# A change to a kernel

A Trainium2 kernel in Tile. Each change is traced through the code before it is run; then its result is given, and at the end why.

## The inputs

From the reference program:

~~~python
D_MODEL = 1024
BATCH = 1
SEQ = 256
DEPTH = 1
N_MIXERS = 2
MLSTM_HEADS = 4
MLSTM_DK = 128
MLSTM_DV = D_MODEL // MLSTM_HEADS
MLSTM_CHUNK = 128
QK_WIDTH = MLSTM_HEADS * MLSTM_DK
V_WIDTH = MLSTM_HEADS * MLSTM_DV
N_GATE_COLS = 4 * MLSTM_HEADS
MLSTM_IN_WIDTH = 2 * QK_WIDTH + 2 * V_WIDTH + N_GATE_COLS
FORGET_BIAS = 3.0
POOL_WINDOWS = (2, 4, 8, 16)
POOL_GROUPS = len(POOL_WINDOWS)
POOL_GROUP_WIDTH = D_MODEL // POOL_GROUPS
D_FF = 4 * D_MODEL
PLE_DIM = 256
N_MLSTM_LAYERS = (DEPTH + N_MIXERS - 1) // N_MIXERS
N_POOL_LAYERS = DEPTH // N_MIXERS
EPS = 1e-6
CHUNK = 64
Q_BLOCK = 128
FOX_HEADS = 8
FOX_HEAD_DIM = 64
FOX_WIDTH = FOX_HEADS * FOX_HEAD_DIM
RWKV_HEADS = 8
RWKV_HEAD_DIM = 64
RWKV_WIDTH = RWKV_HEADS * RWKV_HEAD_DIM
W_LORA = 64
A_LORA = 64
G_LORA = 128
GN_EPS = 64e-5
PEER_HEADS = 8
PEER_N_KEYS = 128
PEER_N_EXPERTS = PEER_N_KEYS * PEER_N_KEYS
PEER_HALF = 128
PEER_TOPK = 16
PEER_TOKEN_BLOCK = 128
DN_ALPHA = (2 * DEPTH) ** 0.25
LN_EPS = 1e-5
def setup_inputs(seed=0):
    out = dict(first_inputs(seed))
    for name, value in second_inputs(seed + 1).items():
        if name != "x":
            out[name + "_2"] = value
    return out
def setup_inputs(seed=0):
    import zlib
    import numpy as np
    out = dict(_drawn_inputs(seed))
    spreads = {}
    factors = {'norm_ple': 5.877,
     'ple_gate_b': 26.945,
     'fox_f_bias_2': 38.144,
     'rwkv_w2_2': 8.0,
     'rwkv_k_k_2': 37.732,
     'rwkv_k_a_2': 3.901,
     'rwkv_ln_g_2': 4.872,
     'rwkv_ln_b_2': 33.527,
     'ln1_b_2': 3.963,
     'ln2_b_2': 5.682}
    for name, (base, spread) in spreads.items():
        noise = np.random.default_rng([zlib.crc32(name.encode()), seed]).standard_normal(out[name].shape)
        drawn = base * np.exp(spread * noise) if base else spread * noise
        out[name] = __import__('jax').numpy.asarray(drawn.astype(out[name].dtype))
    for name, factor in factors.items():
        out[name] = (out[name] * factor).astype(out[name].dtype)
    return out
~~~

## The kernel

This version passes the check below. Parts that the changes do not touch are left out, as marked.

~~~python
import math
from contextlib import ExitStack
from itertools import chain
import concourse.bass as bass
import concourse.tile as tile
from concourse import mybir
from concourse._compat import with_exitstack
F = mybir.dt.float32
R = mybir.dt.float32r
BF = mybir.dt.bfloat16
I32 = mybir.dt.int32
U32 = mybir.dt.uint32
AF = mybir.ActivationFunctionType
OP = mybir.AluOpType
PSUM = bass.MemoryType.PSUM
S, D = 256, 1024
# ... lines 17 to 19 left out
def block_kernel(ctx: ExitStack, tc: tile.TileContext, I, out):
    nc = tc.nc
    V, A, T, G = nc.vector, nc.scalar, nc.tensor, nc.gpsimd
    fixed = ctx.enter_context(tc.tile_pool(name="fixed", bufs=1))
    xap = ctx.enter_context(tc.tile_pool(name="xap", bufs=1))
    wst, xts = ExitStack(), ExitStack()
    const = wst.enter_context(tc.tile_pool(name="const", bufs=1, side="right"))
    sm = wst.enter_context(tc.tile_pool(name="sm", bufs=4, side="right"))
    wraw = wst.enter_context(tc.tile_pool(name="wraw", bufs=4, side="right"))
    WF = 1056
    rings = [(wst.enter_context(tc.tile_pool(name="wsp", bufs=3, side="right")), WF)]
# ... lines 31 to 53 left out
    def cmp_const(nm, src, val, op, pool=const):
        t = pool.tile([128, 128], F, name=nm)
        V.tensor_scalar(t, src, float(val), None, op0=op)
        return t
    ident = fixed.tile([128, 128], F, name="ident")
    G.tensor_scalar(ident, jp, 0.0, None, op0=OP.is_equal)
# ... lines 60 to 63 left out
    for nm, n in (("norm_mlp", 8), ("norm_ple", 8), ("norm_final", 8),
                  ("mlstm_head_norm", 8), ("rwkv_mu_2", 14), ("rwkv_a0_2", 4),
                  ("rwkv_k_k_2", 4), ("rwkv_k_a_2", 4), ("rwkv_r_k_2", 4)):
# ... lines 67 to 74 left out
    def row_const(nm, src1d, n, pool=const, **kw):
        t = pool.tile([128, n], F, name=nm, **kw)
        G.dma_start(out=t, in_=bcast(src1d, n))
        return t
    man0 = ExitStack()
    man0.enter_context(tc.manual_schedule(engines=MAN | {mybir.EngineType.Activation}))
# ... lines 81 to 84 left out
        for _ in range(n):
# ... lines 86 to 103 left out
        V.tensor_scalar(t, v.bitcast(I32), 1, None, op0=OP.logical_shift_right)
# ... lines 105 to 129 left out
    def to_T(h, tbs, gain, tag="xt", nk=8, pool=xtp, cs=None, lazy=False, bank=pb):
        x1 = pool.tile([128, nk, S], R, tag=tag + "1", name=tag + "1")
        x2 = pool.tile([128, nk, S], R, tag=tag + "2", name=tag + "2")
# ... lines 133 to 162 left out
    def wload(W, k0, kn, pieces, eng=None, tags=("w1", "w2")):
# ... lines 164 to 167 left out
        w1, w2 = (ring.tile([128, width], R, tag=w, name="w") for w in tags)
# ... lines 169 to 174 left out
        A.activation(out=w1[:, :kn * cn], in_=raw[:, :kn * cn], func=AF.Copy)
# ... lines 176 to 179 left out
        T.matmul(o, lhsT=a1, rhs=b1, start=start, stop=False)
        T.matmul(o, lhsT=a1, rhs=b2, start=False, stop=False)
        T.matmul(o, lhsT=a2, rhs=b1, start=False, stop=stop)
    def gemm(W, pieces, xt, jobs, nk=8, pair=None, order=None):
        x1, x2 = xt
# ... lines 185 to 191 left out
        for n, k0 in enumerate(order):
            kn = min(kc, nk - k0)
            w1, w2 = wload(W, k0, kn, pieces)
            if pair is not None and n + 1 < len(order):
                pair(order[n + 1])
            for kk in range(kn):
                k = k0 + kk
                for n, (o, bank, t, a, b) in enumerate(jobs):
                    st = k == order[0] and first[bank] == n
# ... lines 201 to 240 left out
        A.activation(out=e, in_=ab, func=AF.Exp, scale=-1.0)
        l = sm.tile([128, n, m], F, tag="ls2", name="ls2", bufs=1)
        A.activation(out=l, in_=e, func=AF.Ln, bias=1.0)
        o = sm.tile([128, n, m], F, tag="ls3", name="ls3", bufs=1)
        V.scalar_tensor_tensor(o, src, 0.0, l, op0=OP.min, op1=OP.subtract)
# ... lines 246 to 249 left out
    mp = mx.enter_context(tc.tile_pool(name="mlstm", bufs=1))
    mw = mx.enter_context(tc.tile_pool(name="mlstm_w", bufs=2))
    gTp = pb()
    ops = [pa(), pa()]
    x1, x2, pair = to_T(x0, (0, 1), "norm_mix", lazy=True)
    xt = x1, x2
# ... lines 256 to 262 left out
    man0.close()
    rbc = row_bc(rstd, "rbc")
    vec_ps = pb()
    T.transpose(vec_ps[:, :128], vecs_raw, ident)
    V.tensor_copy(vecs, vec_ps[:, :128])
    gT = mp.tile([16, S], F, name="gT")
    A.activation(out=gT, in_=gTp[:16, :S], func=AF.Copy)
    gps = pb()
    for t in range(2):
        T.transpose(gps[:, t * 16:(t + 1) * 16], gT[:, t * 128:(t + 1) * 128], ident[:16, :16])
# ... lines 273 to 283 left out
    so = mp.tile([128, 2, D], F, name="so")
    for t in range(2):
        A.activation(out=so[:, t, 512:1024], in_=ops[t], func=AF.Sigmoid, scale=rstd[:, t:t + 1])
# ... lines 287 to 312 left out
    for t in range(2):
        o = grp[:8, t * 128:(t + 1) * 128]
        T.matmul(o, lhsT=gp[:, t, 0], rhs=ident, start=True, stop=False)
        T.matmul(o, lhsT=gp[:, 1 - t, 1], rhs=anti, start=False, stop=True)
# ... lines 317 to 327 left out
    for t in range(2):
        T.matmul(mps[:, t * 8:(t + 1) * 8], lhsT=mr[:, 128 + t * 128:256 + t * 128], rhs=ident[:8, :8],
# ... lines 330 to 338 left out
    A.activation(out=em, in_=em, func=AF.Exp, scale=-1.0)
# ... lines 340 to 346 left out
    for h in range(H):
# ... lines 348 to 351 left out
        for d in range(2):
            mb = pb()
            for t in range(2):
                col = mt[:, t, h:h + 1] if d == 0 else mt[:, 1 - t, 4 + h:5 + h]
                T.matmul(mb[:, t * 128:(t + 1) * 128], lhsT=col.to_broadcast([128, 128]),
                         rhs=ident if d == 0 else anti, start=True, stop=True)
# ... lines 358 to 366 left out
            A.activation(out=e, in_=e, func=AF.Exp, scale=-1.0)
            p = mp.tile([128, 384], F, name=f"pt{h}_{d}")
# ... lines 369 to 381 left out
    for c in range(2):
        ps = tok_gemm(w_in, 1024 + c * 512, xt)
        for t in range(2):
            A.activation(out=vt[:, t, 2 * c:2 * c + 2, 0:256], in_=ps[t].rearrange("p (h v) -> p h v", h=2),
                         func=AF.Copy, scale=rstd[:, t:t + 1])
    hh = mp.tile([128, 2, D], F, name="hh")
    hs = mp.tile([128, 8], F, name="hs")
    hv = mp.tile([128, 8], F, name="hv")
    def heads(t, h0):
        for h in (h0, h0 + 1):
# ... lines 392 to 403 left out
            A.activation(out=o, in_=nps[0][:, 0:256], func=AF.Copy, scale=rd[:, 0:1])
            V.scalar_tensor_tensor(o, nps[1][:, 0:256], rd[:, 1:2], o, op0=OP.mult, op1=OP.add)
            junk = jkp.tile([128, D], BF, tag="junk", name="junk")
            c = h // 2 * 4 + t * 2 + h % 2
            A.activation(out=junk[:, :256], in_=o, func=AF.Square, accum_out=hs[:, c:c + 1])
# ... lines 409 to 427 left out
    for t in range(2):
        A.activation(out=so[:, t, 0:512], in_=ps[t], func=AF.Sigmoid, scale=rstd[:, t:t + 1])
# ... lines 430 to 432 left out
    h1 = res.tile([128, 2, D], F, tag="h", name="h1")
    x1, x2, pair = to_T(h1, (0, 1), "norm_mlp", lazy=True, bank=pa)
    xt = x1, x2
    for c in range(2):
        ps = tok_gemm(I["mlstm_w_out"][0], c * 512, ht, order=(4, 6, 0, 2),
# ... lines 438 to 442 left out
    mx.close()
    rstd = rms_stats(h1)
    r2 = sm.tile([128, 2], F, tag="r2", name="r2", bufs=1)
    V.tensor_tensor(r2, rstd, rstd, op=OP.mult)
    with tc.tile_pool(name="mlp", bufs=2) as lp:
        acc = [[pa() for c in range(2)] for t in range(2)]
        def hidden(n0):
            p4 = feat_gemm(I["mlp_w1"][0], ((n0 * 128, 512),), xt, pb)
            s1 = lp.tile([128, 4, S], R, tag="s1", name="s1")
            s2 = lp.tile([128, 4, S], R, tag="s2", name="s2")
            for q in range(2):
# ... lines 454 to 458 left out
                o2 = s2[:, q * 2:q * 2 + 2].rearrange("p a b -> p (a b)")
                A.activation(out=o1, in_=sq, func=AF.Copy)
                V.tensor_tensor(o2, sq, o1.bitcast(F), op=OP.subtract)
            return s1, s2
# ... lines 463 to 488 left out
        T.transpose(ps[:, :128], l0, ident)
# ... lines 490 to 501 left out
        V.tensor_scalar(dec, dec, dmid, None, op0=OP.subtract)
        for n0 in range(0, 32, 4):
            s1, s2 = nxt
            if n0 < 28:
                nxt = hidden(n0 + 4)
            for k in range(4):
                w1, w2 = wload(I["mlp_w2"][0], n0 + k, 1, ((0, D),))
                for t in range(2):
                    ts = slice(t * 128, (t + 1) * 128)
                    for c in range(2):
                        cs = slice(c * 512, (c + 1) * 512)
                        mm3(acc[t][c], (s1[:, k, ts], s2[:, k, ts]), (w1[:, 0, cs], w2[:, 0, cs]),
                            n0 + k == 0, n0 + k == 31)
        h2 = res.tile([128, 2, D], F, tag="h", name="h2")
        for t in range(2):
            for c in range(2):
                V.scalar_tensor_tensor(h2[:, t, c * 512:(c + 1) * 512], acc[t][c], r2[:, t:t + 1],
                                       h1[:, t, c * 512:(c + 1) * 512], op0=OP.mult, op1=OP.add)
    ALPHA = 2.0 ** 0.25
    nf_bc = row_const("nf_bc", I["norm_final"], D, res, tag="row")
    xa = xap.tile([128, 2, D], F, name="xa")
    plx = ExitStack()
    lp = plx.enter_context(tc.tile_pool(name="ple", bufs=1))
    pr = lp.tile([128, 2, 256], F, name="pr")
    nc.sync.dma_start(out=pr, in_=row_major(I["p"][0, 0]))
    p1, p2 = to_T(pr, (0, 1), None, tag="pt", nk=2, pool=lp)
    pw = lp.tile([128, 2, D], F, name="pw")
    for c in range(2):
        ps = tok_gemm(I["ple_w"][0], c * 512, (p1, p2), nk=2, bank=pb)
        for t in range(2):
            A.activation(out=pw[:, t, c * 512:(c + 1) * 512], in_=ps[t], func=AF.Copy)
    xt = to_T(h2, (0, 1), "norm_ple", bank=pa)
    rstd = rms_stats(h2)
    fvx, wszx = ExitStack(), ExitStack()
    fv = fvx.enter_context(tc.tile_pool(name="fox_v", bufs=1, side="right"))
    vF = fv.tile([128, 2, 512], F, name="vF")
    rings[:] = rings * 3 + [(wszx.enter_context(tc.tile_pool(name="wsz", bufs=2, side="right")), D)] * 2
    turn[0] = 0
    h3 = res.tile([128, 2, D], F, tag="h", name="h3")
    Wg = I["ple_gate_w"][0]
    nfs = lp.tile([128, D], F, name="nfs")
    A.activation(out=nfs, in_=nf_bc, func=AF.Copy, scale=ALPHA * math.sqrt(D))
    ss = sm.tile([128, 2, 2], F, tag="ss4", name="ss4")
    def gated(t, c, ps):
# ... lines 546 to 549 left out
        A.activation(out=z, in_=z, func=AF.Sigmoid)
# ... lines 551 to 553 left out
        junk = jkp.tile([128, D], BF, tag="junk", name="junk")
        A.activation(out=junk[:, :512], in_=h3[:, t, cs], func=AF.Square, accum_out=ss[:, t, c:c + 1])
        yield
    def normed(t, ps):
        yield from gated(t, 1, ps)
        v = sm.tile([128, 1], F, tag="lnv", name="lnv")
        V.scalar_tensor_tensor(v, ss[:, t, 0:1], D * 1e-6, ss[:, t, 1:2], op0=OP.add, op1=OP.add)
# ... lines 561 to 566 left out
    for t, ps in enumerate(tok_gemm(Wg, 0, xt)):
        for _ in gated(t, 0, ps):
            pass
    man0 = ExitStack()
    man0.enter_context(tc.manual_schedule(engines=MAN))
    values_w, norms = [], []
    def norm_next(t, n=1):
        for _ in range(n):
            next(norms[t], None)
    def chained(t, ps):
        norms.append(normed(t, ps))
        if t == 0:
            values_w.append(wload(I["w_in_2"][0], 0, 2, ((1024, 512),)))
# ... lines 580 to 584 left out
    W2 = I["w_in_2"][0]
    x1, x2, pair = to_T(xa, (0, 1), None, cs=1.0 / ALPHA, lazy=True)
    xt = x1, x2
# ... lines 588 to 590 left out
    def values_load(m):
        if m:
            values_w.append(wload(W2, 2 * m, 2, ((1024, 512),), G if m < 3 else V))
        return values_w[m]
    def values(t, ps):
        A.activation(out=vF[:, t], in_=ps, func=AF.Copy)
# ... lines 597 to 601 left out
    man0.close()
    wszx.close()
    rings[:] = rings[:1]
    plx.close()
    b1.close()
    mid = ExitStack()
    m2 = mid.enter_context(tc.tile_pool(name="mid", bufs=1))
    yf1 = m2.tile([128, 4, S], R, name="yf1")
    yf2 = m2.tile([128, 4, S], R, name="yf2")
    yr = [[m2.tile([128, 4, 128], R, name=f"yr{t}{i}") for i in range(2)] for t in range(2)]
    sgp = mid.enter_context(tc.tile_pool(name="sgp", bufs=1))
    mixp = ExitStack()
    rp = mixp.enter_context(tc.tile_pool(name="rwkv", bufs=1))
    rwx = ExitStack()
    rw = rwx.enter_context(tc.tile_pool(name="rwkv_f", bufs=1))
    RB = 1544
    lo_raw = rw.tile([128, 512], F, name="lo_raw")
    A.dma_start(out=lo_raw[0:64], in_=I["rwkv_w2_2"][0])
    A.dma_start(out=lo_raw[64:128], in_=I["rwkv_a2_2"][0])
    g2 = rp.tile([128, 512], F, name="g2")
    A.dma_start(out=g2, in_=I["rwkv_g2_2"][0])
    w0_bc = rw.tile([128, 512], F, tag="vT", name="w0_bc")
    A.dma_start(out=w0_bc, in_=bcast(I["rwkv_w0_2"][0], 512))
    lng = rp.tile([128, 512], F, name="lng")
    A.dma_start(out=lng, in_=bcast(I["rwkv_ln_g_2"][0], 512))
    lnb = rp.tile([128, 512], F, name="lnb")
    A.dma_start(out=lnb, in_=bcast(I["rwkv_ln_b_2"][0], 512))
# ... lines 629 to 633 left out
    A.dma_start(out=fb, in_=I["fox_f_bias_2"][0].rearrange("(p o) -> p o", o=1))
    def shifted(dst, c0):
# ... lines 636 to 644 left out
        for b in range(n):
            f = c0 // 128 + b
            ps = bps[b // 2][:, (b % 2) * S:(b % 2 + 1) * S]
            A.activation(out=dst[:, b], in_=ps, func=AF.Copy, scale=omu[:, f:f + 1])
# ... lines 649 to 655 left out
    A.activation(out=tw, in_=lor[0:64, 0], func=AF.Tanh)
    sgl = rp.tile([128, S], F, name="sgl")
    A.activation(out=sgl, in_=lor[:, 1], func=AF.Sigmoid)
# ... lines 659 to 661 left out
        T.matmul(ps, lhsT=tw[:, t * 128:(t + 1) * 128], rhs=lo_raw[0:64], start=True, stop=True)
        V.tensor_tensor(sw[:, t], ps, w0_bc, op=OP.add)
    A.activation(out=sw, in_=sw, func=AF.Sigmoid)
# ... lines 665 to 668 left out
        A.activation(out=aT[:, f], in_=ps[:, :S], func=AF.Sigmoid, bias=vec("rwkv_a0_2", f))
    kn = rp.tile([128, 4, S], F, name="kn")
    for f in range(4):
        A.activation(out=kn[:, f], in_=kT_[:, f], func=AF.Square, scale=vec("rwkv_k_k_2", f))
# ... lines 673 to 681 left out
    for b in range(2):
        ps = pb()
        for j in range(2):
            f = 2 * b + j
            for t in range(2):
                T.transpose(ps[:, j * S + t * 128:j * S + (t + 1) * 128], rn[:, t, f], ident)
# ... lines 688 to 701 left out
    for f in range(4):
# ... lines 703 to 709 left out
        A.activation(out=Pe, in_=p3, func=AF.Exp)
        A.activation(out=Pi, in_=p3, func=AF.Exp, scale=-1.0)
# ... lines 712 to 714 left out
        V.tensor_tensor(b_, b_, a_, op=OP.mult)
        V.tensor_tensor(c2(b_), c2(b_), Pi[:, :, 1:129], op=OP.mult)
        V.tensor_scalar(a_, a_, -1.0, vec("rwkv_k_a_2", f), op0=OP.add, op1=OP.mult)
        V.scalar_tensor_tensor(a_, a_, 1.0, k_, op0=OP.add, op1=OP.mult)
# ... lines 719 to 725 left out
        for i, src in enumerate((vT[:, f, 0:128], vT[:, f, 128:256], b_[:, 0:128], k_[:, 0:128])):
            T.transpose(ps[:, i * 128:(i + 1) * 128], src, ident)
        fs = slice(f * 128, (f + 1) * 128)
        p4 = ps.rearrange("p (i t) -> p i t", i=4)
        A.activation(out=vtok[:, :, fs], in_=p4[:, 0:2], func=AF.Copy)
        A.activation(out=bktok[:, :, fs], in_=p4[:, 2:4], func=AF.Copy)
    bon = rp.tile([128, 2, 8], F, name="bon")
    V.tensor_copy(bon, bps[:, :16].rearrange("p (t h) -> p t h", t=2))
    foxp = ExitStack()
    fp = foxp.enter_context(tc.tile_pool(name="fox", bufs=1))
    fw = foxp.enter_context(tc.tile_pool(name="fox_w", bufs=2))
    qF = fp.tile([128, 4, S], F, name="qF")
    kF = fp.tile([128, 4, S], F, name="kF")
    for dst, c0 in ((qF, 0), (kF, 512)):
        for b, ps in enumerate(feat_gemm(W2, ((c0, 512),), xt)):
            A.activation(out=dst[:, 2 * b:2 * b + 2], in_=ps.rearrange("p (k t) -> p k t", k=2), func=AF.Copy)
    ps = pb()
    for t in range(2):
        T.transpose(ps[:, t * 8:(t + 1) * 8], fT[:, t * 128:(t + 1) * 128], ident[:8, :8])
# ... lines 745 to 765 left out
    for i in range(3):
        V.tensor_copy(sel[32 * i:32 * i + 8], ident[32 * i:32 * i + 8, 32 * i:32 * i + 8])
    idb = fp.tile([128, 128], BF, name="idb")
    V.tensor_copy(idb, ident)
    negb = fp.tile([128, 128], BF, name="negb")
    V.tensor_scalar(negb, jp, 0.0, -BIG, op0=OP.is_gt, op1=OP.mult)
    for f in range(4):
        yps = pb()
        for h in (2 * f, 2 * f + 1):
# ... lines 775 to 781 left out
            nm = fw.tile([128, 2], F, tag="nm", name="nm")
            su = fw.tile([128, 2], F, tag="su", name="su")
            P = fw.tile([128, 384], F, tag="P", name="P")
            V.tensor_reduce(out=nm[:, 0:1], in_=sc[:, 0:128], op=OP.max, axis=mybir.AxisListType.X)
            V.tensor_reduce(out=nm[:, 1:2], in_=sc[:, 128:384], op=OP.max, axis=mybir.AxisListType.X)
            V.tensor_scalar(nm, nm, -0.125, None, op0=OP.mult)
            for t, o0, n in ((0, 0, 128), (1, 128, 256)):
                A.activation(out=P[:, o0:o0 + n], in_=sc[:, o0:o0 + n], func=AF.Exp, scale=0.125,
                             bias=nm[:, t:t + 1], accum_out=su[:, t:t + 1])
# ... lines 791 to 794 left out
            for j in range(3):
                T.transpose(tp[:, j * 128:(j + 1) * 128], P[:, j * 128:(j + 1) * 128], ident)
            pT = fw.tile([128, 384], F, tag="pT", name="pT")
            A.activation(out=pT, in_=tp[:, :384], func=AF.Copy)
# ... lines 799 to 802 left out
        A.activation(out=yf1[:, f], in_=yps[:, :S], func=AF.Copy)
        V.tensor_tensor(yf2[:, f], yps[:, :S], yf1[:, f].bitcast(F), op=OP.subtract)
    foxp.close()
    fvx.close()
    rwx.close()
    rl_ = mixp.enter_context(tc.tile_pool(name="rwkv_l", bufs=2))
# ... lines 809 to 812 left out
    def build(g):
        MM, Y = {}, {}
        MMs[g], Ys[g] = MM, Y
        for c in range(2):
            ts = slice(c * 128, (c + 1) * 128)
            Y[c] = rl_.tile([128, 4, 128], F, tag="Y", name="Y", bufs=4)
            for h in range(4):
# ... lines 820 to 827 left out
                V.tensor_tensor(Y[c][:, h], Y[c][:, h], ident, op=OP.add)
                MM[c, h] = m
                yield
    def inverse(g):
        MM, Y, X = MMs[g], Ys[g], {}
        for b in range(1, 7):
            for c in range(2):
                px = pb()
                for h in range(4):
                    T.transpose(px[:, h * 128:(h + 1) * 128], Y[c][:, h], ident)
                X[c] = rl_.tile([128, 4, 128], F, tag="X", name="X")
                A.activation(out=X[c], in_=q4(px), func=AF.Copy)
# ... lines 840 to 853 left out
    def recur(g, c, pa):
# ... lines 855 to 866 left out
        A.activation(out=Z, in_=zp[:, :256], func=AF.Copy)
# ... lines 868 to 871 left out
        A.activation(out=SA, in_=sp[:, :256], func=AF.Copy)
# ... lines 873 to 895 left out
    def finish(g, c, yp, pa):
# ... lines 897 to 901 left out
        st = sm.tile([128, 4, 6], F, tag="gst", name="gst")
        ag = sm.tile([128, 4, 2], F, tag="gag", name="gag")
        for h in range(4):
            V.bn_stats(out=st[:, h], in_=yp[:, cols(h)])
        for h in range(4):
            V.bn_aggr(out=ag[:, h], in_=st[:, h:h + 1])
# ... lines 908 to 914 left out
        V.tensor_tensor(h4(yt), h4(yt), bc(rsqrt(va, 4)), op=OP.mult)
        V.tensor_tensor(yt, yt, vb_, op=OP.add)
# ... lines 917 to 920 left out
        for j in range(2):
            T.transpose(ps[:, j * 128:(j + 1) * 128], yt[:, j * 128:(j + 1) * 128], ident)
        p3 = ps[:, :256].rearrange("p (k t) -> p k t", k=2)
        ks = slice(2 * g, 2 * g + 2)
        A.activation(out=yr[c][0][:, ks], in_=p3, func=AF.Copy)
        V.tensor_tensor(yr[c][1][:, ks], p3, yr[c][0][:, ks].bitcast(F), op=OP.subtract)
    sg = sgp.tile([128, 2, 2, D], F, name="sg")
# ... lines 928 to 931 left out
    xts.close()
    rings.append((wst.enter_context(tc.tile_pool(name="wsx", bufs=3, side="right")), D))
    def pieces(W, c0, nk):
        return [wload(W, k0, 2, ((c0, 512),)) for k0 in range(0, nk, 2)]
    def tile_gemm(ws, x12, order):
        o = pa()
        for k in order:
            w1, w2 = ws[k // 2]
            mm3(o, (x12[0][:, k], x12[1][:, k]), (w1[:, k % 2], w2[:, k % 2]), k == order[0], k == order[-1])
        return o
    for _ in build(0):
        pass
    more1 = build(1)
    for n, _ in enumerate(inverse(0)):
        if n >= 2 and n % 2 == 0:
            next(more1, None)
    for _ in more1:
        pass
    for n, _ in enumerate(inverse(1)):
# ... lines 951 to 956 left out
    for c in range(2):
        cs = slice(c * 512, (c + 1) * 512)
        ps = tok_gemm(I["p_fox_2"][0], c * 512, (yf1, yf2), nk=4)
        for t in range(2):
            V.tensor_tensor(sg[:, t, 0, cs], ps[t], sg[:, t, 0, cs], op=OP.mult)
    wp = [pieces(I["p_rwkv_2"][0], c * 512, 4) for c in range(2)]
    mixp.close()
    rings[:] = [rings[(turn[0] + i) % 2] for i in range(2)]
    rings.append((wst.enter_context(tc.tile_pool(name="wsy", bufs=2, side="right")), D))
    rings0 = list(rings)
    rings[:] = [rings[i] for i in (0, 1, 2, 0, 2)]
    turn[0] = 0
    stp_ = wst.enter_context(tc.tile_pool(name="stage", bufs=4, side="right"))
    lnp = wst.enter_context(tc.tile_pool(name="ln1", bufs=1, side="right"))
    ln = {}
    for nm in ("ln1_g_2", "ln1_b_2"):
        ln[nm] = row_const(nm, I[nm][0], D, lnp)
    def half_T(src, c):
        ps = pb()
        for k in range(4):
            T.transpose(ps[:, k * 128:(k + 1) * 128], src[:, (4 * c + k) * 128:(4 * c + k + 1) * 128], ident)
        return ps.rearrange("p (k t) -> p k t", k=4)
    wo = [pieces(I["w_o_2"][0], 0, 8)]
    mT = []
    for t in range(2):
        h1_, h2_ = [stp_.tile([128, 8, 128], R, tag="st", name=f"st{i}") for i in range(2)]
        mT.append((h1_, h2_))
        for c in range(2):
# ... lines 985 to 989 left out
            p3 = half_T(sg[:, t, 0], c)
            A.activation(out=h1_[:, ks], in_=p3, func=AF.Copy)
            V.tensor_tensor(h2_[:, ks], p3, h1_[:, ks].bitcast(F), op=OP.subtract)
    mid.close()
    rcx.close()
    pe_ = ctx.enter_context(tc.tile_pool(name="peer", bufs=1))
    late = ExitStack()
    ub = ctx.enter_context(tc.tile_pool(name="ub", bufs=6))
    tk = late.enter_context(tc.tile_pool(name="topk", bufs=1))
    wo.append([wload(I["w_o_2"][0], 0, 2, ((512, 512),))])
    rings[:] = [(ub, D)]
    wo[1] += [wload(I["w_o_2"][0], k0, 2, ((512, 512),), tags=("u", "u")) for k0 in (2, 4, 6)]
    qx = ExitStack()
    qp = qx.enter_context(tc.tile_pool(name="query", bufs=1))
    xF = stp_.tile([128, 8, S], F, name="xF", bufs=1)
    MMS = (*range(2, 48, 3), *range(50, 124, 4))
    utab, vtab = I["peer_u_2"][0], I["peer_v_2"][0]
    vhalf = vtab.rearrange("e (a d) -> (e a) d", a=2)
    io = pe_.tile([128, 128], F, name="io")
    G.iota(io, pattern=[[1, 128]], base=0, channel_multiplier=0, allow_small_or_imprecise_dtypes=True)
    idx_u, idx_v, ex_all, gate_all, hd_all, sc_all, c_all, tr_all = ({} for _ in range(8))
    for t in range(2):
        idx_u[t] = pe_.tile([128, 128], I32, name=f"idxu{t}")
        idx_v[t] = pe_.tile([128, 128], I32, name=f"idxv{t}")
        ex_all[t] = pe_.tile([128, 2, 128], F, name=f"ex{t}")
        gate_all[t] = pe_.tile([128, 128], F, name=f"gate{t}")
        hd_all[t] = pe_.tile([128, 128], F, name=f"hd{t}")
        c_all[t] = pe_.tile([128, 128], F, name=f"c{t}")
# ... lines 1018 to 1022 left out
    for j in range(2):
        nc.sync.dma_start(out=skr[:, 8 * j:8 * j + 8], in_=I["peer_sub_keys_2"][0, 4 * j:4 * j + 4].rearrange("h s k d -> k (h s) d"))
    def keys(h):
        ps = pb()
        for i in range(4):
            T.transpose(ps[:, i * 128:(i + 1) * 128], skr[:, 2 * h + i], ident)
        A.activation(out=skT[:, 2 * h:2 * h + 4], in_=ps.rearrange("p (a b) -> p a b", a=4), func=AF.Copy)
    keys(0)
    Wq = I["peer_w_q_2"][0]
# ... lines 1032 to 1036 left out
    def query(h, t):
        ps = pa()
        for k in range(8):
            for j in range(2):
                w = wq[h // 2, k // 2][:, k % 2, (h % 2) * 256 + j * 128:(h % 2) * 256 + (j + 1) * 128]
                T.matmul(ps[:, j * 128:(j + 1) * 128], lhsT=w, rhs=xF[:, k, t * 128:(t + 1) * 128],
# ... lines 1043 to 1046 left out
        A.activation(out=q, in_=ps[:, :256].rearrange("p (j t) -> p j t", j=2), func=AF.Copy)
# ... lines 1048 to 1050 left out
        A.activation(out=sc_all[t][:, h], in_=ps[:, :256].rearrange("p (j k) -> p j k", j=2), func=AF.Copy)
        yield
    x2 = xa
    bst = pe_.tile([128, 2, 2, 6], F, name="bst")
    def add_half(t, c, o):
        z = xa[:, t, c * 512:(c + 1) * 512]
        V.tensor_tensor(z, o, z, op=OP.add)
        V.bn_stats(out=bst[:, t, c], in_=z)
    def first_norm(t):
        ag = sm.tile([128, 2], F, tag="bnag", name="bnag", bufs=2)
        V.bn_aggr(out=ag, in_=bst[:, t])
# ... lines 1062 to 1064 left out
        if t == 0:
            nm = sm.tile([128, 1], F, tag="nmu", name="nmu", bufs=2)
            V.tensor_scalar(nm, ag[:, 0:1], -1.0, None, op0=OP.mult)
        for c in range(2):
            z = xa[:, t, c * 512:(c + 1) * 512]
            g = ln["ln1_g_2"][:, c * 512:(c + 1) * 512]
            if t == 0 and c == 0:
                A.activation(out=z, in_=z, func=AF.Identity, bias=nm)
# ... lines 1073 to 1078 left out
        for c in range(2):
            z = xa[:, t, c * 512:(c + 1) * 512]
            V.scalar_tensor_tensor(z, z, rs, ln["ln1_b_2"][:, c * 512:(c + 1) * 512], op0=OP.mult, op1=OP.add)
            yield from range(3 if t else 0)
            A.activation(out=xF[:, 4 * c:4 * c + 4, t * 128:(t + 1) * 128], in_=half_T(xa[:, t], c), func=AF.Copy)
            yield
    rings = rings0
    wq_load(0, [wraw.tile([128, WF], F, tag="raw", name="raw") for _ in range(4)])
    man = ctx.enter_context(ExitStack())
    man.enter_context(tc.manual_schedule(engines=MAN))
# ... lines 1089 to 1091 left out
    for _ in first_norm(0):
        pass
    for c in range(1, 4):
        wq_load(c, [r.tile([128, n], R, tag=w, name="raw").bitcast(F) for r, n in rings[:2] for w in ("w1", "w2")])
    for _ in query(0, 0):
        pass
    o1.append(tile_gemm(wo[1], mT[1], (*range(2, 8), 0, 1)))
    for h in (2, 4, 6):
        keys(h)
    for _ in chain(*(query(h, 0) for h in range(1, 4))):
# ... lines 1102 to 1132 left out
    def experts(t, h0, nh, bp, tif, a, b, w):
# ... lines 1134 to 1159 left out
        V.scalar_tensor_tensor(idx_u[t][:, cs], ex[:, 0], 128.0, ex[:, 1], op0=OP.mult, op1=OP.add)
        yield
    def select(t, h0, nh, early=False):
# ... lines 1163 to 1169 left out
        for h in range(nh):
            rows = [(sc[:, h0 + h, j], tv[:, h, j], ti[:, h, j]) for j in range(2)]
            yield from top8(rows)
            if early:
                tif = tk.tile([128, 1, 2, 8], F, tag="tif8", name="tif8")
                V.tensor_copy(tif, ti[:, :, :, :8])
                yield from top8(best(candidates(tv, 1, 8)))
                yield from experts(t, h0, 1, bp, tif, 0, 8, 8)
                yield
            yield from next8(rows)
        tif = places(ti, nh)
        yield
        cand = candidates(tv, nh, 16)
        yield
        yield from top8(best(cand))
        yield from next8(best(cand))
        nm = tk.tile([128, 2], F, tag="nm", name="nm")[:, :nh]
        V.tensor_scalar(nm, bs[:, :, 0], -1.0, None, op0=OP.mult)
        su = tk.tile([128, 2], F, tag="su", name="su")[:, :nh]
        gate = gate_all[t][:, hs].rearrange("p (h k) -> p h k", h=nh)
        for h in range(nh):
            A.activation(out=gate[:, h], in_=bs[:, h], func=AF.Exp, bias=nm[:, h:h + 1], accum_out=su[:, h:h + 1])
        yield from experts(t, h0, nh, bp, tif, 8 if early else 0, 16, 16)
        ready.update((t, h0 + h) for h in range(nh))
        V.tensor_scalar(idx_v[t][:, hs], idx_u[t][:, hs], 2.0, 1.0, op0=OP.mult, op1=OP.add)
        V.reciprocal(out=su, in_=su)
        yield
# ... lines 1197 to 1202 stand in the diff
            return stp_.tile([128, 8, 128], R, tag="st", name="ust").bitcast(F).rearrange("p k t -> p (k t)")
        return ub.tile([128, D], R, tag="u", name="u").bitcast(F)
# ... lines 1205 to 1214 stand in the diff
                T.transpose(ps[:, k * 128:(k + 1) * 128], u[:, (k0 + k) * 128:(k0 + k + 1) * 128], ident)
# ... lines 1216 to 1227 stand in the diff
        jk = ub.tile([128, D], BF, tag="jk", name="jk", bufs=1)
        V.scalar_tensor_tensor(jk, u, 1.0, x2[:, t], op0=OP.mult, op1=OP.mult,
                               accum_out=hd_all[t][:, s:s + 1])
    LS = 112
    def slots_T(t, a, i, n=128):
        ps = pb()
        T.transpose(ps[:n, :128], a, ident)
        A.activation(out=tr_all[t][:n, i], in_=ps[:n, :128], func=AF.Copy, scale=-1.0 if i == 1 else 1.0)
    def weights(t, a, b):
        c_ = c_all[t][:, a:b]
# ... lines 1238 to 1249 stand in the diff
            e1 = gt_.tile([128, 128], F, tag="e1", name="e1")[:ns]
            V.tensor_scalar(e1, io[:ns], tr_all[t][:ns, 0, n:n + 1], tr_all[t][:ns, 2, n:n + 1],
# ... lines 1252 to 1275 stand in the diff
    def paced(gen, steps, n):
        for i in range(n):
            advance(gen, steps * (i + 1) // n - steps * i // n)
            yield
    ONE, TWO = 31, 47
    def others():
        for h in range(4, 8):
            for _ in query(h, 0):
                yield from pause(6)
        yield from first_norm(1)
        for h in range(8):
            for _ in query(h, 1):
                yield from pause(4)
    def pause(n):
        yield from range(n)
    for n, _ in enumerate(select(0, 0, 1, True)):
        if n == 40:
            add_half(1, 0, o1[0])
    add_half(1, 1, o1[1])
    qs = others()
    s1 = select(0, 1, 1)
    s2 = chain(select(0, 2, 1), select(0, 3, 1), *(select(0, h, 2) for h in (4, 6)), select(1, 0, 2))
    later = chain(paced(s1, ONE, 9), paced(s2, 2 * ONE, 24), paced(s2, TWO, 22), paced(s2, 2 * TWO, 58))
    due = {}
# ... lines 1300 to 1306 stand in the diff
            u_diag(*due.pop(n))
        advance(qs)
        advance(later)
    assert not due
    advance(s2, 1000)
# ... lines 1312 to 1362 stand in the diff
            slots_T(1, c_all[1][:, :LS], 2, LS)
# ... lines 1364 to 1373 stand in the diff
        w = ub.tile([128, D], R, tag="u", name="w").bitcast(F)
        wt[b] = w.rearrange("p (b c) -> p b c", b=2)
        nc.sync.dma_start(out=wt[b], in_=vtab[b * 256:(b + 1) * 256, 0:512].rearrange("(b p) c -> p b c", p=128))
# ... lines 1377 to 1406 stand in the diff
        z = x2[:, t, :512]
        if t == 0:
            V.scalar_tensor_tensor(z, z, ALPHA, acc[t], op0=OP.mult, op1=OP.add)
        else:
            V.tensor_tensor(z, z, acc[t], op=OP.add)
        yield
        V.bn_stats(out=st[:, t, 0], in_=z)
        yield
    def last_norm(t):
        z = x2[:, t]
        ag = sm.tile([128, 2], F, tag="bnag", name="bnag", bufs=2)
        V.bn_aggr(out=ag, in_=st[:, t])
        v = sm.tile([128, 1], F, tag="lnv", name="lnv")
        V.tensor_scalar(v, ag[:, 1:2], 1e-5, None, op0=OP.add)
        nm = sm.tile([128, 1], F, tag="nmu", name="nmu", bufs=2)
        V.tensor_scalar(nm, ag[:, 0:1], -1.0, None, op0=OP.mult)
        for c in range(2):
            cs = slice(c * 512, c * 512 + 512)
            if t and c:
                V.scalar_tensor_tensor(z[:, cs], z[:, cs], ag[:, 0:1], ln["ln2_g_2"][:, cs], op0=OP.subtract, op1=OP.mult)
            else:
                A.activation(out=z[:, cs], in_=z[:, cs], func=AF.Identity, bias=nm)
                G.tensor_tensor(z[:, cs], z[:, cs], ln["ln2_g_2"][:, cs], op=OP.mult)
        yield
        for rs in rsqrt_steps(v, 1):
            yield
        for c in range(2):
            cs = slice(c * 512, c * 512 + 512)
            if t:
                V.scalar_tensor_tensor(z[:, cs], z[:, cs], rs, ln["ln2_b_2"][:, cs], op0=OP.mult, op1=OP.add)
            else:
                A.activation(out=z[:, cs], in_=z[:, cs], func=AF.Copy, scale=rs)
# ... lines 1439 to 1449 stand in the diff
                dense(t, b)
                dense(t, b + 1)
        if b < 62:
            for _ in range((b // 2 + 1) * VN // 31 - b // 2 * VN // 31):
                v_next()
    for b in range(58, 64):
        dense(1, b)
    while v_next():
        if left[0] < END:
            advance(end)
    advance(end, 1000)
    for _ in chain(low_half(1), last_norm(1)):
        pass
    man.close()
_INS = ["x", "p", "norm_mix", "norm_mlp", "norm_ple", "norm_final", "mlstm_w_in", "mlstm_b_gates",
        "mlstm_head_norm", "mlstm_w_out", "mlp_w1", "mlp_w2", "ple_w", "ple_gate_w", "ple_gate_b",
        "w_in_2", "fox_f_bias_2", "rwkv_mu_2", "rwkv_w0_2", "rwkv_w2_2", "rwkv_a0_2", "rwkv_a2_2",
        "rwkv_g2_2", "rwkv_k_k_2", "rwkv_k_a_2", "rwkv_r_k_2", "rwkv_ln_g_2", "rwkv_ln_b_2", "p_fox_2",
        "p_rwkv_2", "w_o_2", "ln1_g_2", "ln1_b_2", "peer_w_q_2", "peer_sub_keys_2", "peer_u_2",
        "peer_v_2", "ln2_g_2", "ln2_b_2"]
_OUT = ((1, S, D), "float32")
def kernel(**inputs):
    import numpy as _np
    import concourse.bacc as _bacc
    import concourse.tile as _tile
    from concourse import mybir as _mybir
    from concourse.bass_utils import run_bass_kernel_spmd as _run
# ... lines 1477 to 1487 left out
~~~

## The check

Each version is built for the chip and then run in the instruction-level simulator with its race detector on. The run must end, and the outputs must be finite and agree with the reference within bounds. A version can fail by a data race, a semaphore race, a deadlock, NaN or inf, wrong values, a read of memory that it has not written, or a refusal by the build. The simulator fills memory that was never written with NaN and refuses most reads of bytes that still belong to an earlier tile. Tile gives a tile its slot at its first write; tiles of one tag take their slots in the order in which the code first writes them, while other ready work may be reordered; a deadlock over slots is found when the kernel is built.

## Change 1, to the kernel above

~~~diff
--- before.py
+++ after.py
@@ -1197,6 +1197,8 @@
         V.tensor_tensor(gate, gate, su[:, :, None].to_broadcast([128, nh, 16]), op=OP.mult)
         yield
     def u_tile(t, s):
+        if t and second and s % 15 >= 6:
+            return second[0].tile([128, D], F, tag="u", name="ust", bufs=9)
         if t == 0 and s % 12 >= 10:
             return rings[2][0].tile([128, D], R, tag="w2", name="ust").bitcast(F)
         if t == 0 and s % 12 >= 6:
@@ -1205,10 +1207,14 @@
     def gather(dst, tab, idx, s):
         G.indirect_dma_start(out=dst, out_offset=None, in_=tab,
                              in_offset=bass.IndirectOffsetOnAxis(ap=idx[:, s:s + 1], axis=0))
-    def u_mm(s):
-        u = u_tile(0, s)
-        gather(u, utab, idx_u[0], s)
-        uT = rings[2][0].tile([128, D], R, tag="w1", name="uT").bitcast(F).rearrange("p (k t) -> p k t", k=8)
+    def u_mm(t, s):
+        u = u_tile(t, s)
+        gather(u, utab, idx_u[t], s)
+        if t:
+            uT, xT = second[0].tile([128, D], F, tag="uT", name="uT", bufs=2), second[1]
+        else:
+            uT, xT = rings[2][0].tile([128, D], R, tag="w1", name="uT").bitcast(F), xF[:, :, :128]
+        uT = uT.rearrange("p (k t) -> p k t", k=8)
         for k0 in range(0, 8, 4):
             ps = pb()
             for k in range(4):
@@ -1216,12 +1222,12 @@
             A.activation(out=uT[:, k0:k0 + 4], in_=ps.rearrange("p (k t) -> p k t", k=4), func=AF.Copy)
         o = pa()
         for k in range(8):
-            T.matmul(o[:, :128], lhsT=uT[:, k], rhs=xF[:, k, :128], start=k == 0, stop=k == 7)
+            T.matmul(o[:, :128], lhsT=uT[:, k], rhs=xT[:, k], start=k == 0, stop=k == 7)
         return o
-    def u_diag(o, s):
+    def u_diag(o, t, s):
         jk = ub.tile([128, D], BF, tag="jk", name="jk", bufs=1)
         V.scalar_tensor_tensor(jk[:, :128], o[:, :128], 1.0, ident, op0=OP.mult, op1=OP.mult,
-                               accum_out=hd_all[0][:, s:s + 1])
+                               accum_out=hd_all[t][:, s:s + 1])
     def u_dot(t, s):
         u = u_tile(t, s)
         gather(u, utab, idx_u[t], s)
@@ -1238,12 +1244,12 @@
         A.activation(out=c_, in_=hd_all[t][:, a:b], func=AF.Gelu)
         V.tensor_tensor(c_, c_, gate_all[t][:, a:b], op=OP.mult)
     def spread_low(t, q):
-        g = AT[:, t * 128 + q * 4:t * 128 + q * 4 + 4]
+        g = AT[t][:, q * 4:q * 4 + 4]
         for n in range(4):
             A.activation(out=g[:, n], in_=io, func=AF.Square, bias=tr_all[t][:, 1, q * 4 + n:q * 4 + n + 1])
         A.activation(out=g, in_=g, func=AF.Relu, scale=-1.0, bias=1.0)
     def spread(t, q, ns=128):
-        g = AT[:, t * 128 + q * 4:t * 128 + q * 4 + 4]
+        g = AT[t][:, q * 4:q * 4 + 4]
         ps = pb()
         for i in range(4):
             n = q * 4 + i
@@ -1252,24 +1258,24 @@
                             op0=OP.is_equal, op1=OP.mult)
             T.matmul(ps[:, i * 128:(i + 1) * 128], lhsT=g[:ns, i], rhs=e1, start=True, stop=True)
         A.activation(out=g, in_=ps.rearrange("p (t i) -> p t i", t=4), func=AF.Copy)
-    def v_load(t, s):
-        p = vd if more and s % 2 else vb
-        v = p.tile([128, 512], F, tag="v", name="v")
-        gather(v, vhalf, idx_v[t], s)
-        return v, c_all[t][:, s:s + 1]
-    def v_add(t, s):
-        v, c_ = v_load(t, s)
-        V.scalar_tensor_tensor(x2[:, t, 512:], v, c_, x2[:, t, 512:], op0=OP.mult, op1=OP.add)
-        if t == 1 and s >= LS:
-            w = vd.tile([128, 512], F, tag="v", name="v")
+    turns = []
+    def v_load(s):
+        if turns and len(turns) % 8 < 4:
+            v = hw.tile([128, D], F, tag="h", name="v")[:, :512]
+        else:
+            v = vd.tile([128, 512], F, tag="v", name="v")
+        if turns:
+            turns.append(0)
+        gather(v, vhalf, idx_v[1], s)
+        return v
+    def v_add(s, v):
+        c_ = c_all[1][:, s:s + 1]
+        V.scalar_tensor_tensor(x2[:, 1, 512:], v, c_, x2[:, 1, 512:], op0=OP.mult, op1=OP.add)
+        if s >= LS:
+            w = hw.tile([128, D], F, tag="h", name="v")[:, :512]
             gather(w, vhalf, idx_l, s - LS)
-            V.scalar_tensor_tensor(x2[:, t, :512], w, c_, x2[:, t, :512], op0=OP.mult, op1=OP.add)
-    def v_mm(s):
-        v, c_ = v_load(0, s)
-        dg = gt_.tile([128, 128], F, tag="dg", name="dg", bufs=3)
-        A.activation(out=dg, in_=ident, func=AF.Copy, scale=c_)
-        T.matmul(acc2, lhsT=dg, rhs=v, start=s == 0, stop=s == NV2 - 1)
-    more = []
+            V.scalar_tensor_tensor(x2[:, 1, :512], w, c_, x2[:, 1, :512], op0=OP.mult, op1=OP.add)
+    second = []
     def advance(gen, n=1):
         for _ in range(n):
             next(gen, None)
@@ -1300,7 +1306,7 @@
     for n in range(128):
         assert (0, n // 16) in ready
         if n in MMS:
-            due[n + 3] = (u_mm(n), n)
+            due[n + 3] = (u_mm(0, n), 0, n)
         else:
             u_dot(0, n)
         if n in due:
@@ -1312,51 +1318,80 @@
     advance(qs, 1000)
     qx.close()
     wst.close()
-    atp = ctx.enter_context(tc.tile_pool(name="atp", bufs=1, side="right"))
+    at0 = ctx.enter_context(tc.tile_pool(name="at0", bufs=1, side="right"))
     gt_ = ctx.enter_context(tc.tile_pool(name="onehot", bufs=6, side="right"))
-    vb = ctx.enter_context(tc.tile_pool(name="vb", bufs=5, side="right"))
+    hw = ctx.enter_context(tc.tile_pool(name="hw", bufs=3, side="right"))
     sm = ctx.enter_context(tc.tile_pool(name="sm2", bufs=2, side="right"))
-    AT = atp.tile([128, S, 128], F, name="AT")
+    secx = ExitStack()
+    sec = secx.enter_context(tc.tile_pool(name="sec", bufs=1, side="right"))
+    AT = [at0.tile([128, 128, 128], F, name="AT0")]
+    xF1 = sec.tile([128, 8, 128], F, name="xF1")
+    for c in range(2):
+        A.activation(out=xF1[:, 4 * c:4 * c + 4], in_=half_T(x2[:, 1], c), func=AF.Copy)
+    second += [sec, xF1]
     weights(0, 0, 128)
     for i, a in enumerate((ex_all[0][:, 0], ex_all[0][:, 1], c_all[0])):
         slots_T(0, a, i)
     acc2 = pa()
-    NV2 = 84
-    VM, SP = (30, 30, 24), 2
-    vm = iter(range(NV2))
-    low0, high0 = iter(range(32)), iter(range(32))
     low1, high1 = iter(range(32)), iter(range(32))
+    SP = 2
     def spread_next(f, it, t, *a):
         q = next(it, None)
         if q is not None:
             f(t, q, *a)
-    def vm_next(n):
-        for _ in range(n):
-            s = next(vm, None)
-            if s is not None:
-                v_mm(s)
+    hs_, hb = {}, iter(range(64))
+    def hload():
+        b = next(hb, None)
+        if b is None:
+            return
+        if second and b % 7 >= 3:
+            w = sec.tile([128, D], F, tag="h", name="wh", bufs=4)
+        else:
+            w = hw.tile([128, D], F, tag="h", name="wh")
+        hs_[b] = w.rearrange("p (b c) -> p b c", b=2)
+        nc.sync.dma_start(out=hs_[b], in_=vtab[b * 256:(b + 1) * 256, 512:].rearrange("(b p) c -> p b c", p=128))
+    def hdense(b):
+        w = hs_.pop(b)
+        for i in range(2):
+            n = b * 2 + i
+            T.matmul(acc2, lhsT=AT[0][:, :, n], rhs=w[:, i], start=n == 0, stop=n == 127)
     s2 = chain(*(select(1, h, 2) for h in (2, 4, 6)))
-    later = paced(s2, 3 * TWO, 62)
+    SEL, HN = 78, 64
+    MMS1 = range(1, 64, 2)
+    later = paced(s2, 3 * TWO, SEL)
     for n in range(128):
         assert (1, n // 16) in ready
-        u_dot(1, n)
-        if n < 64:
+        if n in MMS1:
+            due[n + 3] = (u_mm(1, n), 1, n)
+        else:
+            u_dot(1, n)
+        if n in due:
+            u_diag(*due.pop(n))
+        if n < SEL:
             advance(later)
-            vm_next((n + 1) * VM[0] // 64 - n * VM[0] // 64)
-            if n % 2:
-                spread_next(spread_low, low0, 0)
-        elif n < LS:
-            vm_next((n - 63) * VM[1] // (LS - 64) - (n - 64) * VM[1] // (LS - 64))
-        else:
-            vm_next((n - LS + 1) * VM[2] // (128 - LS) - (n - LS) * VM[2] // (128 - LS))
-        if n == 64:
+        if n < 64 and n % 2 == 0:
+            spread_low(0, n // 2)
+            spread(0, n // 2)
+        if n == HN - 8:
+            for _ in range(3):
+                hload()
+        if n >= HN:
+            hload()
+            hdense(n - HN)
+        if n == SEL:
             advance(s2, 1000)
+            late.close()
+            vd = ctx.enter_context(tc.tile_pool(name="vd", bufs=5))
+            for nm in ("ln2_g_2", "ln2_b_2"):
+                ln[nm] = row_const(nm, I[nm][0], D, vd, bufs=1)
+            second.clear()
+            secx.close()
+            at1 = ctx.enter_context(tc.tile_pool(name="at1", bufs=1, side="right"))
+            AT.append(at1.tile([128, 128, 128], F, name="AT1"))
             for i in range(2):
                 slots_T(1, ex_all[1][:, i], i)
-        if 64 <= n < LS:
-            for _ in range((n - 63) * 32 // (LS - 64) - (n - 64) * 32 // (LS - 64)):
-                spread_next(spread, high0, 0)
-                spread_next(spread_low, low1, 1)
+        if SEL < n < LS:
+            spread_next(spread_low, low1, 1)
         if n == LS:
             weights(1, 0, LS)
         if n == LS + 1:
@@ -1364,10 +1399,7 @@
         if n >= LS + 2:
             for _ in range(SP):
                 spread_next(spread, high1, 1, LS)
-    assert not any(next(i, None) is not None for i in (low0, high0, low1))
-    late.close()
-    vd = ctx.enter_context(tc.tile_pool(name="vd", bufs=5, side="right"))
-    more.append(1)
+    assert next(low1, None) is None and not due
     acc = [pa(), pa()]
     wt = {}
     def vload(b):
@@ -1377,30 +1409,36 @@
     def dense(t, b):
         for i in range(2):
             n = b * 2 + i
-            T.matmul(acc[t], lhsT=AT[:, t * 128:(t + 1) * 128, n], rhs=wt[b][:, i], start=n == 0, stop=n == 127)
-    for b in range(6):
+            T.matmul(acc[t], lhsT=AT[t][:, :, n], rhs=wt[b][:, i], start=n == 0, stop=n == 127)
+    vq = iter([*range(LS, 128), *range(LS)])
+    ahead = [(s, v_load(s)) for s in [next(vq) for _ in range(4)]]
+    PRE = 6
+    for b in range(PRE):
         vload(b)
-    vm_next(1000)
-    V.scalar_tensor_tensor(x2[:, 0, 512:], x2[:, 0, 512:], ALPHA, acc2, op0=OP.mult, op1=OP.add)
     A.activation(out=x2[:, 1], in_=x2[:, 1], func=AF.Copy, scale=ALPHA)
     weights(1, LS, 128)
     idx_l = pe_.tile([128, 128 - LS], I32, name="idxl")
     V.tensor_scalar(idx_l, idx_v[1][:, LS:], -1.0, None, op0=OP.add)
     for q in high1:
         spread(1, q, LS)
-    vs = iter([(0, s) for s in range(NV2, 128)] + [(1, s) for s in (*range(LS, 128), *range(LS))])
-    for nm in ("ln2_g_2", "ln2_b_2"):
-        ln[nm] = row_const(nm, I[nm][0], D, vd, bufs=1)
+    V.scalar_tensor_tensor(x2[:, 0, 512:], x2[:, 0, 512:], ALPHA, acc2, op0=OP.mult, op1=OP.add)
     st = pe_.tile([128, 2, 2, 6], F, name="st")
-    left = [128 - NV2 + 128]
+    V.bn_stats(out=st[:, 0, 1], in_=x2[:, 0, 512:])
+    left = [128]
     def v_next():
-        v = next(vs, None)
-        if v is None:
+        for _ in range(2 if turns and len(ahead) < 7 else 1):
+            s = next(vq, None)
+            if s is not None:
+                ahead.append((s, v_load(s)))
+        if not ahead:
             return False
-        v_add(*v)
+        s, v = ahead.pop(0)
+        v_add(s, v)
         left[0] -= 1
-        if v in ((0, 127), (1, LS - 1)):
-            V.bn_stats(out=st[:, v[0], 1], in_=x2[:, v[0], 512:])
+        if s == 127:
+            turns.append(0)
+        if s == LS - 1:
+            V.bn_stats(out=st[:, 1, 1], in_=x2[:, 1, 512:])
         return True
     o2 = out[0].rearrange("(t p) d -> t p d", p=128)
     def low_half(t):
@@ -1439,11 +1477,11 @@
                 G.tensor_tensor(z[:, cs], z[:, cs], ln["ln2_b_2"][:, cs], op=OP.add)
             nc.sync.dma_start(out=o2[t][:, cs], in_=z[:, cs])
     end = chain(low_half(0), last_norm(0))
-    END = 14
-    VN = 160
+    END = 10
+    VN = 112
     for b in range(0, 64, 2):
         for i in (b, b + 1):
-            if i >= 6:
+            if i >= PRE:
                 vload(i)
         for t in range(2):
             if t == 0 or b < 58:
~~~

### Trace

1. Hunks in order.
 - `u_tile`: odd residues for t=1 go to `second[0]`, tag "u", 9 slots.
 - `u_mm`/`u_diag`: take `t`; for t=1 they use tag "uT" (2 slots) and `xF1`.
 - `spread_low`/`spread`: index `AT[t]` instead of one [128,256,128] tile.
 - `v_load`/`v_add`: token tile 1 only; tiles come from `vd` "v" or `hw` "h". `v_mm` and tag "dg" go.
 - First loop: passes `(0, n)` to `u_mm` and `due`.
 - Second loop: new pools `at0`, `hw` (3), `sec`, later `at1` and a left-side `vd`; `hload`/`hdense` accumulate the high half of tile 0 in `acc2`.
 - Tail: gathers run ahead through `ahead` and `turns`; `PRE`, `END`, `VN` change.

2. Space. `AT` was 131072 bytes. Now `AT0` takes 65536. `sec` is xF1 4096 + u 9*4096 = 36864 + uT 8192 + h 4*4096 = 16384, total 65536, the size of `AT1`. `vb` 10240 plus `dg` 1536 become `hw` 12288, growth 512 bytes. `vd` moves left into the space of `tk`. The whole total cannot be formed from the printed lines. On the left side `tk` was opened after `ub`, and `qp` is closed before, so `late.close()` removes the top pool.

3. Names and operands. `xF1` is filled by ACT from `half_T(x2[:, 1], c)` for c = 0, 1, all eight k blocks, after the calls of `advance(qs)` in the first loop finished `first_norm(1)`. `u_mm(1, n)` reads `xT[:, k]` as [128,128] F against `uT` F: legal. `hload` and gathers write SBUF only; PSUM is read by V and A only.

4. Does `due` reach a closed pool? `MMS1` is 1..63 odd, so the last diag is n = 66, below 78. `u_tile(1, 78)` has 78 % 15 = 3 and takes `ub`. From 79 on `second` is empty, so `ub`. These closures hold.

5. Is `acc2` safe beside the rotating `pa()` tiles? Its first write is `hdense(0)` at n = 64, after the first write of `u_mm(1, 63)`. The MLP holds four `pa()` tiles at once, so four slots exist. Later only `acc` (two) is added. One group with start at n = 0 and stop at 127 runs in that bank, and nothing else opens there.

6. Does tile 0's `AT[0]` exist before `hdense`? At even n below 64, `spread_low(0, n // 2)` then `spread(0, n // 2)` run q = 0..31, ending at n = 62. `hdense(0)` starts at 64. Every b from 0 to 63 covers 256 rows, 16384 in total, and columns 512:1024. Correct values.

7. Selection pace: 141 steps over 78. By n = 32 there are 57 steps, more than 47; by n = 64, 115, more than 94. The readiness asserts hold. At n = 78 `advance(s2, 1000)` ends it before `late.close()`. `low1` gets n = 79..111, 33 calls for 32, so the assert holds. `high1` gets 28 in the loop and 4 after.

8. Which loads are pending at `secx.close()`? n = 56 issues b = 0, 1, 2 (all `hw`). n = 64 issues b = 3: 3 % 7 = 3, so `sec`; then `hdense(0)`. In general iteration n issues b = n - 61 and consumes n - 64. At n = 77: b = 16, residue 2, `hw`. At n = 78 the lines run `hload()` with b = 17, `hdense(14)`, and only then the `if n == SEL:` block. 17 % 7 = 3 and `second` is not yet cleared, so `w = sec.tile([128, D], F, tag="h", name="wh", bufs=4)`. Pending are 15 and 16 in `hw` and 17 in `sec`.

9. The same iteration does `second.clear()`, `secx.close()`, then opens `at1` at that side of the stack and creates `AT1`, whose size covers all of `sec`. `hdense(17)` runs at n = 81 and reads `hs_.pop(17)`, a tile of the closed pool. At n = 79 `spread_low(1, 0)` already makes the first write of `AT1`. Tile 17 is the ninth "h" tile of `sec` (3-6, 10-13, 17), so it sits in slot 0 of that tag. If tags lie in first-use order, that is near byte 49152, block q = 24 of `AT1`, written only at n = 103. The values might survive, yet in the code the first write of `AT1` stands before that read. Whether the release of tile 17 is placed at the close or after its last accessor, n = 81, is not shown by the printed lines. In the second case ACT's write would wait for PE's `hdense(17)`. PE there does not wait on `AT1`, so no cycle would arise.

10. Tail slots. Four `v_load` calls with `turns` empty use `vd` (5 slots); each `v_next` loads one and adds one until s = 127. Then `turns` has length 1: three `hw`, four `vd`, then lengths 8..11 give four `hw` in a row on three slots. The fourth gather waits until a later `v_add`. Does V wait on Pool in between? In `last_norm(0)` the results of `G.tensor_tensor` go to A, G and the output DMA, never to V; `rsqrt_steps` works on `v`. No cycle. `w` for s >= 112 also takes "h", and is consumed in the same call.

11. Coverage of the tail: `vq` gives 112..127 then 0..111, all 128. `VN` = 112 are taken in the loop, the remaining 16 in the while. `bn_stats` for tile 1 fires on s = 111, the last; for tile 0 after the ALPHA update from `acc2`. `ALPHA` scaling of `x2[:, 1]` precedes every `v_add`. Indices are right.

12. Weighing. Steps 2 to 7, 10 and 11 close. What stays open is step 8: the load of b = 17 lands in `sec`, and its reader comes three iterations later, after `at1` is opened on the bytes. The forecast is a refused read of bytes that belong to another tile. The reservation is that a release waiting for all accessors could still order it correctly.

Verdict before the run: it reads memory that it has not written, or goes out of bounds (chance of passing: 42 in 100).

### Result

The version passed the check.

## Why change 1 passed

A near version deadlocked:

~~~text
DeadlockException: Deadlock detected!
Tile v_12285 (needed by I-12288, InstDMACopy from kernel.py::1208) is waiting for a slot of tag 'v' (without tag= or offset=, a tile's tag is its name) of pool 'vd' (bufs=5); all of that tag's slots are held by v_12164, v_12168, v_12172, v_12260, v_12280.
Tile v_12323 (needed by I-12326, InstDMACopy from kernel.py::1208) is waiting for a slot of tag 'h' of pool 'hw' (bufs=3); all of that tag's slots are held by v_12270, v_12313, v_12318.
If the tiles on a line above must be live at the same time, raise bufs= for their tag or give some of them another tag.
  line 1519, in kernel: with _tile.TileContext(nc) as tc:
~~~

From that version to this one:

~~~diff
--- before.py
+++ after.py
@@ -1259,12 +1259,12 @@
             T.matmul(ps[:, i * 128:(i + 1) * 128], lhsT=g[:ns, i], rhs=e1, start=True, stop=True)
         A.activation(out=g, in_=ps.rearrange("p (t i) -> p t i", t=4), func=AF.Copy)
-    turns = [0]
-    def v_tile():
-        turns[0] += 1
-        if turns[0] % 8 < 3:
-            return hw.tile([128, D], F, tag="h", name="v")[:, :512]
-        return vd.tile([128, 512], F, tag="v", name="v")
+    turns = []
     def v_load(s):
-        v = v_tile()
+        if turns and len(turns) % 8 < 4:
+            v = hw.tile([128, D], F, tag="h", name="v")[:, :512]
+        else:
+            v = vd.tile([128, 512], F, tag="v", name="v")
+        if turns:
+            turns.append(0)
         gather(v, vhalf, idx_v[1], s)
         return v
@@ -1273,5 +1273,5 @@
         V.scalar_tensor_tensor(x2[:, 1, 512:], v, c_, x2[:, 1, 512:], op0=OP.mult, op1=OP.add)
         if s >= LS:
-            w = v_tile()
+            w = hw.tile([128, D], F, tag="h", name="v")[:, :512]
             gather(w, vhalf, idx_l, s - LS)
             V.scalar_tensor_tensor(x2[:, 1, :512], w, c_, x2[:, 1, :512], op0=OP.mult, op1=OP.add)
@@ -1412,5 +1412,5 @@
             T.matmul(acc[t], lhsT=AT[t][:, :, n], rhs=wt[b][:, i], start=n == 0, stop=n == 127)
     vq = iter([*range(LS, 128), *range(LS)])
-    ahead = [(s, v_load(s)) for s in [next(vq) for _ in range(6)]]
+    ahead = [(s, v_load(s)) for s in [next(vq) for _ in range(4)]]
     PRE = 6
     for b in range(PRE):
@@ -1427,7 +1427,8 @@
     left = [128]
     def v_next():
-        s = next(vq, None)
-        if s is not None:
-            ahead.append((s, v_load(s)))
+        for _ in range(2 if turns and len(ahead) < 7 else 1):
+            s = next(vq, None)
+            if s is not None:
+                ahead.append((s, v_load(s)))
         if not ahead:
             return False
@@ -1435,4 +1436,6 @@
         v_add(s, v)
         left[0] -= 1
+        if s == 127:
+            turns.append(0)
         if s == LS - 1:
             V.bn_stats(out=st[:, 1, 1], in_=x2[:, 1, 512:])
~~~

The tail could most easily break where `v_add` gathers `w` between two VectorE reads while prefetched `v` tiles sit in slots. The message's rule: a tile waits until a slot of its tag is free. VectorE, in code order, cannot reach the next `v_add` before it has read `w`.

Near version: turns 1 and 2 go to `hw`, turns 3 to 6 (s = 114..117) to `vd`, turn 7 (118) to `vd`, turn 9 (119) to `hw`, turn 11 (120) to `vd`. Turn 12 is `w` for 114. By then `vd` holds 115, 116, 117, 118, 120: likely v_12164, v_12168, v_12172, v_12260, v_12280, with v_12285 waiting. A slot frees only at `v_add(115)`, behind the read of `w`. The `h` line is likely downstream.

Now `w = hw.tile([128, D], F, tag="h", name="v")[:, :512]` takes a tag that no prefetch holds until `if s == 127:` appends to `turns`. Before that, four `vd` tiles ahead plus one make five. Afterwards there is no `w`; each load waits only for adds of tiles already gathered. Pending tiles peak at eight.

On a chip. No chip run of this version is shown, and a pass in the simulator leaves that open.

The trace in hindsight. Steps 9 and 12 went wrong. The count of step 8 is right: b = 17 lands in `sec` at n = 78 and is read at n = 81. What was left as an open question, "Whether the release of tile 17 is placed at the close or after its last accessor", became the forecast. Tile's release depends on all accessors of a tile, so the first write of `AT1` waits for `hdense(17)`. Step 9 itself found that PE does not wait on `AT1`, which closes the matter.

Step 10 was near the real risk but thin. "consumed in the same call" does not free a slot for `w`; what does is that no prefetch uses `hw` while s >= 112. It also left out that after s = 127 `range(2 if turns and len(ahead) < 7 else 1)` loads two per call until seven remain. Step 1 misread `s % 15 >= 6`: for t = 1 it sends residues 6 to 14 of 15 to `second[0]`, not the odd ones; step 4 used the condition correctly. Its fourth `hw` load in a row does stall, but only behind adds whose tiles are already loaded.

To carry over. When prefetched tiles and a tile gathered and used inside the consuming call share a tag, count the slots held at that inner gather; if all are held and the next release lies behind its reader on an engine that `tc.manual_schedule` keeps in code order, Tile finds a deadlock. A tile still read after its pool closes delays the first write of the successor on its bytes until that read; this is safe as long as that read does not wait on the successor, which would be a cycle.
